# A change to a kernel

A Trainium2 kernel in Tile. Each change is traced through the code before it is run; then its result is given, and at the end why.

## The inputs

From the reference program:

~~~python
D_MODEL = 1024
BATCH = 1
SEQ = 1024
DEPTH = 1
DEC_BATCH = 8
DEC_SEQ = 4
PAST_LEN = 8192
PAGE_SIZE = 128
M_HEADS = 4
M_DK = D_MODEL // 8
M_DV = D_MODEL // 8
M_WIDTH = M_HEADS * M_DV
M_CHUNK = 128
A_HEADS = 8
A_KV_HEADS = 2
A_GROUP = A_HEADS // A_KV_HEADS
A_HEAD_DIM = 64
A_WIDTH = A_HEADS * A_HEAD_DIM
A_KV_WIDTH = A_KV_HEADS * A_HEAD_DIM
WINDOW = 128
ROT_DIM = A_HEAD_DIM // 4
ROPE_THETA = 500000.0
NORM_EPS = 1e-6
IN_SIZES = (M_HEADS * M_DK, M_HEADS * M_DK, M_WIDTH, M_HEADS, M_HEADS, M_WIDTH, M_WIDTH,
            A_WIDTH, A_KV_WIDTH, A_KV_WIDTH, A_WIDTH, D_MODEL, D_MODEL)
IN_COLS = sum(IN_SIZES)
kernel_name = 'hybrid_mlstm_swa_sink_step'
_drawn_inputs = setup_inputs
def setup_inputs(seed: int = 0) -> dict:
    key = jax.random.key(seed)
    ks = jax.random.split(key, 24)
    f32 = jnp.float32
    cw = min(WINDOW, PAST_LEN)
    nrm = lambda k, shape, s: jax.random.normal(k, shape, f32) * s
    b_f = jnp.linspace(3.0, 6.0, M_HEADS, dtype=f32)[None, :] + nrm(ks[17], (DEPTH, M_HEADS), 0.1)
    return {
        'x_prompt': nrm(ks[0], (BATCH, SEQ, D_MODEL), 1.0),
        'x_sample': nrm(ks[1], (DEC_BATCH, DEC_SEQ, D_MODEL), 1.0),
        'state_C': nrm(ks[2], (DEPTH, DEC_BATCH, M_HEADS, M_DK, M_DV), 1.0),
        'state_n': nrm(ks[3], (DEPTH, DEC_BATCH, M_HEADS, M_DK), 1.0),
        'state_m': jax.random.uniform(ks[4], (DEPTH, DEC_BATCH, M_HEADS), f32, 0.0, 2.0),
        'cache_k': nrm(ks[5], (DEPTH, DEC_BATCH, cw, A_KV_HEADS, A_HEAD_DIM), 1.0),
        'cache_v': nrm(ks[6], (DEPTH, DEC_BATCH, cw, A_KV_HEADS, A_HEAD_DIM), 1.0),
        'c_prompt': nrm(ks[7], (BATCH, D_MODEL), 1.0),
        'c_sample': nrm(ks[8], (DEC_BATCH, D_MODEL), 1.0),
        'w_ada': nrm(ks[9], (DEPTH, D_MODEL, 3 * D_MODEL), 0.5 * D_MODEL ** -0.5),
        'b_ada': nrm(ks[10], (DEPTH, 3 * D_MODEL), 0.02),
        'g_norm': 1.0 + nrm(ks[11], (DEPTH, D_MODEL), 0.02),
        'w_in': nrm(ks[12], (DEPTH, D_MODEL, IN_COLS), D_MODEL ** -0.5),
        'b_igate': nrm(ks[13], (DEPTH, M_HEADS), 0.1) - 1.0,
        'b_fgate': b_f,
        'g_mnorm': 1.0 + nrm(ks[14], (DEPTH, M_WIDTH), 0.02),
        'sinks': nrm(ks[15], (DEPTH, A_HEADS), 1.0),
        'w_m_out': nrm(ks[16], (DEPTH, M_WIDTH, D_MODEL), M_WIDTH ** -0.5),
        'w_a_out': nrm(ks[18], (DEPTH, A_WIDTH, D_MODEL), A_WIDTH ** -0.5),
        'w_out': nrm(ks[19], (DEPTH, D_MODEL, D_MODEL), D_MODEL ** -0.5),
        'g_final': 1.0 + nrm(ks[20], (D_MODEL,), 0.02),
    }
def setup_inputs(seed=0):
    import zlib
    import numpy as np
    out = dict(_drawn_inputs(seed))
    spreads = {}
    factors = {}
    for name, (base, spread) in spreads.items():
        noise = np.random.default_rng([zlib.crc32(name.encode()), seed]).standard_normal(out[name].shape)
        drawn = base * np.exp(spread * noise) if base else spread * noise
        out[name] = __import__('jax').numpy.asarray(drawn.astype(out[name].dtype))
    for name, factor in factors.items():
        out[name] = (out[name] * factor).astype(out[name].dtype)
    return out
~~~

## The kernel

This version passes the check below. Parts that the changes do not touch are left out, as marked.

~~~python
from contextlib import ExitStack
import numpy as np
import concourse.bacc as bacc
import concourse.bass as bass
import concourse.tile as tile
from concourse import mybir
from concourse.bass_utils import run_bass_kernel_spmd
F32 = mybir.dt.float32
F32R = mybir.dt.float32r
I32 = mybir.dt.int32
BF16 = mybir.dt.bfloat16
AF = mybir.ActivationFunctionType
ALU = mybir.AluOpType
AX = mybir.AxisListType
PSUM = bass.MemoryType.PSUM
DRAM = bass.MemoryType.DRAM
D = 1024
SEQ = 1024
NB = 8
NT = 4
NS = NB * NT
T = SEQ + NS
NH = 4
PAST = 8192
WIN = 128
EPS = 1e-6
NEG = -1e30
KT = D // 128
PIECES = ((0, 384), (384, 384), (768, 288))
GROUPS = ((0, 1, 2), (3, 4, 5), (6, 7))
C_ID, C_S9, C_TRI, C_CM, C_AM, C_TS, C_CS, C_RS, C_S32, C_BM = 0, 128, 137, 265, 393, 649, 681, 713, 745, 777
C_END = 785
def shape_constants():
# ... lines 34 to 41 left out
    s = np.arange(NS)
    ok = (s[:, None] // NT == s[None] // NT) & (s[:, None] <= s[None])
    c[:NS, C_TS:C_TS + NS] = ok
    c[:NS, C_CS:C_CS + NS] = np.where(ok, 0, NEG)
    c[:NH, C_RS:C_RS + NS] = np.where(s % NT == 0, NEG, 0)[None]
    for r in range(9):
        c[r::32, C_S9 + r] = 1
    for r in range(NS):
        c[r::32, C_S32 + r] = 1
    c[:NS, C_BM:C_BM + NB] = s[:, None] // NT == np.arange(NB)[None]
    inv = (f(500000.0) ** (-np.arange(0, 16, 2, dtype=f) / f(16))).astype(f)
    pos = np.concatenate([np.arange(SEQ), PAST + s % NT]).astype(f)
    ang = (pos[None, :] * inv[:, None]).astype(f)
    cs, sn = np.cos(ang).astype(f), np.sin(ang).astype(f)
# ... lines 56 to 62 left out
    r = np.arange(128)
    t = r % NT
    sm = np.full((128, 2, WIN + NS), NEG, f)
    for u in range(2):
        b = u * 4 + r // 32
        sm[:, u, :WIN] = np.where(np.arange(WIN)[None] > t[:, None], 0, NEG)
        sm[:, u, WIN:] = np.where((s[None] // NT == b[:, None]) & (s[None] % NT <= t[:, None]), 0, NEG)
    return c, rope, sm
def job_columns():
    o = np.cumsum([0, 512, 512, 512, 4, 4, 512, 512, 512, 128, 128, 512, 1024])
    mq, mk, mv, mi, mf, mo, mz, aq, ak, av, az, gm, ga = (int(v) for v in o)
    i = np.arange(128)
    pair = lambda g: (i // 64 * 4 + g) * 64 + i % 64
    cols = {("ak", 0): ak + i, ("av", 0): av + i}
    for g in range(4):
# ... lines 78 to 82 left out
    for d in range(KT):
        cols["ga", d] = ga + d * 128 + i
        cols["gm", d] = gm + d * 128 + i
    return cols, np.arange(mi, mi + 8), np.concatenate([pair(g) for g in range(4)])
JOBS = {n: i for i, n in enumerate(job_columns()[0])}
class Side:
    def __init__(self, limits):
        self.now = 0.0
        self.streams = {n: {"max": m, "gap": g, "wait": [], "live": [], "next": 0.0} for n, (m, g) in limits.items()}
    def add(self, stream, gen):
        self.streams[stream]["wait"].append(gen)
    def step(self, st, item):
        try:
            item[1] = self.now + next(item[0])
        except StopIteration:
            st["live"].remove(item)
    def tick(self):
        for st in self.streams.values():
            if st["wait"] and len(st["live"]) < st["max"] and self.now >= st["next"]:
                st["live"].append([st["wait"].pop(0), self.now])
                st["next"] = self.now + st["gap"]
            for item in list(st["live"]):
                if self.now >= item[1]:
                    self.step(st, item)
                    break
    def finish(self, *names):
        for n in names:
            st = self.streams[n]
            while st["wait"] or st["live"]:
                if not st["live"]:
                    st["live"].append([st["wait"].pop(0), self.now])
                item = st["live"][0]
                self.now = max(self.now, item[1])
                self.step(st, item)
def body(tc, a):
    nc = tc.nc
    with ExitStack() as ctx:
        cp = ctx.enter_context(tc.tile_pool(name="cp", bufs=1))
        sp = ctx.enter_context(tc.tile_pool(name="sp", bufs=1))
        ps = ctx.enter_context(tc.tile_pool(name="ps", bufs=1, space=PSUM))
        dp = ctx.enter_context(tc.tile_pool(name="dp", bufs=1, space=DRAM))
        def pg(shape, name):
            return ps.tile(shape, F32, tag="g", bufs=2, name=name)
        def pa(shape, name):
            return ps.tile(shape, F32, tag="a", bufs=2, name=name)
        def pb(shape, name):
            return ps.tile(shape, F32, tag="b", bufs=2, name=name)
        def po(shape, name):
            return ps.tile(shape, F32, tag="o", bufs=2, name=name)
        def zt(shape, name, dt=F32):
            return sp.tile(shape, dt, tag="z", bufs=20, name=name)
        def ht(shape, name, dt=F32):
            return sp.tile(shape, dt, tag="half", bufs=7, name=name)
        def sm(shape, name, bufs=3, dt=F32):
            return sp.tile(shape, dt, tag=name, bufs=bufs, name=name)
        V, S, G = nc.vector, nc.scalar, nc.gpsimd
        dma = nc.sync.dma_start
        side = Side({"m": (1, 0.0), "a": (2, 6.0), "x": (1, 0.0)})
        last_pe = [None]
        def in_order(ins):
            i = getattr(ins, "ins", ins)
            if last_pe[0] is not None:
                tc.add_manual_dep(i, last_pe[0].name, mybir.DependencyInfo(
                    mybir.DependencyClass.NoSync, mybir.DependencyReason.DATA), reason="order of the products")
            last_pe[0] = i
        def mm(out, lhsT, rhs, start, stop):
            n = int(np.prod(rhs.shape[1:]))
            side.now += max(n, 250) / 2400 if rhs.dtype == F32R else max(n * 4, 128) / 2400
            in_order(nc.tensor.matmul(out, lhsT, rhs, start=start, stop=stop))
        def tr(out, in_, idn):
            side.now += 0.11
            in_order(nc.tensor.transpose(out, in_, idn))
        def recip_sqrt(v, shape, name):
            yi = sm(shape, name + "_y", 2)
            w = sm(shape, name + "_w", 2)
            V.tensor_scalar(yi.bitcast(I32), v.bitcast(I32), 1, None, op0=ALU.logical_shift_right)
            V.tensor_scalar(yi.bitcast(I32), yi.bitcast(I32), -1, 0x5F3759DF, op0=ALU.mult, op1=ALU.add)
            V.tensor_scalar(v, v, -0.5, None, op0=ALU.mult)
            for _ in range(3):
                V.tensor_tensor(w, yi, yi, op=ALU.mult)
                V.tensor_tensor(w, w, v, op=ALU.mult)
                V.scalar_tensor_tensor(yi, w, 1.5, yi, op0=ALU.add, op1=ALU.mult)
            return yi
        cst = cp.tile([128, C_END], F32, name="cst")
        dma(cst[:, :C_TRI], a["cst"][:, :C_TRI])
        ident = cst[:, C_ID:C_ID + 128]
        tri = cst[:, C_TRI:C_TRI + 128]
        cmask = cst[:, C_CM:C_CM + 128]
        amask = cst[:, C_AM:C_AM + 256]
        ones = tri[:1]
        cT = ht([128, KT, 9], "cT")
        dma(cT, a["cT"])
        vec = cp.tile([128, 36], F32, name="vec")
        dma(vec, a["vec"])
        gmn, bada, gnorm = vec[:, 0:4], vec[:, 4:28], vec[:, 28:36]
        def load_x(p):
            kn = 2 if p < 2 else 3
            ts = []
            for k in range(0, KT, kn):
                m = min(kn, KT - k)
                t = zt([128, m, PIECES[p][1]], f"x{p}_{k}")
                dma(t, a[f"xT{p}"][:, k:k + m])
                ts += [t[:, i] for i in range(m)]
            return ts
        xT = [load_x(p) for p in range(3)]
        ct = ht([128, KT, 9], "ct")
        S.activation(ct, cT, AF.Tanh, scale=0.5)
        V.scalar_tensor_tensor(ct, ct, 1.0, cT, op0=ALU.add, op1=ALU.mult)
        c32 = cp.tile([128, KT, 32], F32, name="c32")
        V.memset(c32, 0.0)
        V.tensor_scalar(c32[:, :, 0:9], ct, 0.5, None, op0=ALU.mult)
        def ada_load(chunk, name):
            raws = []
            for kk in range(KT // 2):
                raw = zt([128, 2, 512], f"adar_{name}{kk}")
                dma(raw, a["w_ada"][chunk, :, 2 * kk:2 * kk + 2])
                raws.append(raw)
            return raws
        def ada_chunk(raws, name, done):
            acc = pb([128, 512], f"ada_{name}")
            for k in range(KT):
                j = 32 * (k % 4)
                mm(acc[j:j + 32], c32[:, k], raws[k // 2][:, k % 2], start=(k < 4), stop=(k >= 4))
                yield 1.0
            mS = ht([128, 512], f"adas_{name}")
            S.copy(mS, acc)
            yield 2.5
            tp = pb([128, 4, 9], f"adat_{name}")
            for j in range(4):
                mm(tp[:, j], mS[:, j * 128:(j + 1) * 128], cst[:, C_S9:C_S9 + 9], start=True, stop=True)
            done(tp)
        A = cp.tile([128, KT, 9], F32, name="A")
        B = cp.tile([128, KT, 9], F32, name="B")
        gateT = cp.tile([128, KT, 9], F32, name="gateT")
        b1 = cp.tile([128, KT], F32, name="b1")
        V.tensor_scalar(b1, bada[:, 8:16], 1.0, None, op0=ALU.add)
        V.tensor_scalar(gmn, gmn, 0.5, None, op0=ALU.mult)
        def bc9(v, j):
            return v[:, 4 * j:4 * j + 4].unsqueeze(2).to_broadcast((128, 4, 9))
        def scale_done(j):
            def f(tp):
                o = A[:, 4 * j:4 * j + 4]
                V.tensor_tensor(o, tp, bc9(b1, j), op=ALU.add)
                V.tensor_tensor(o, o, bc9(gnorm, j), op=ALU.mult)
            return f
        def shift_done(j):
            return lambda tp: V.tensor_tensor(B[:, 4 * j:4 * j + 4], tp, bc9(bada[:, 0:8], j), op=ALU.add)
        def gate_done(j):
            return lambda tp: V.tensor_tensor(gateT[:, 4 * j:4 * j + 4], tp, bc9(bada[:, 16:24], j), op=ALU.add)
        hh = sp.tile([128, KT, T], F32R, tag="hh", bufs=1, name="hh")
        hl = sp.tile([128, KT, T], F32R, tag="hl", bufs=1, name="hl")
        one = cp.tile([128, 128], F32, name="one")
        V.memset(one, 1.0)
        def x_sq(p):
            c0, n = PIECES[p]
            acc = po([128, 384], f"xs{p}")
            for k in range(KT):
                sq = ht([128, 384], "xsq")
                S.activation(sq[:, :n], xT[p][k], AF.Square)
                j = 32 * (k % 4)
                mm(acc[j:j + 32, :n], one[:, 0:32], sq[:, :n], start=(k < 4), stop=(k >= 4))
            sums = ht([128, 384], "xsum")
            S.copy(sums[:, :n], acc[:, :n])
            return sums
        def x_rs(ps_, sums):
            blocks = [(p, i, min(128, PIECES[p][1] - i * 128)) for p in ps_ for i in range(3)]
            nb = len(blocks)
            cols = pg([128, nb], f"xc{ps_[0]}")
            for j, (p, i, m) in enumerate(blocks):
                mm(cols[:m, j:j + 1], sums[p][:, i * 128:i * 128 + m], cst[:, C_S9:C_S9 + 1], start=True, stop=True)
            ssq = cp.tile([128, nb], F32, name=f"ssq{nb}")
            if m < 128:
                V.memset(ssq[:, nb - 1:nb], 1.0)
                V.tensor_scalar(ssq[:m, nb - 1:nb], cols[:m, nb - 1:nb], 1.0 / D, EPS, op0=ALU.mult, op1=ALU.add)
            full = nb - (m < 128)
            V.tensor_scalar(ssq[:, :full], cols[:, :full], 1.0 / D, EPS, op0=ALU.mult, op1=ALU.add)
            rs = recip_sqrt(ssq, [128, nb], f"xr{nb}")
            dgs = {p: ht([128, 384], f"xdg{p}") for p in ps_}
            for j, (p, i, m) in enumerate(blocks):
                V.tensor_scalar(dgs[p][:m, i * 128:i * 128 + m], ident[:m, :m], rs[:m, j:j + 1], None, op0=ALU.mult)
            return dgs
        def x_rows(p, dg):
            rows = (pa, pa, pg)[p]([128, 384], f"xb{p}")
            for i in range(3):
                m = min(128, PIECES[p][1] - i * 128)
                c = slice(i * 128, i * 128 + m)
                mm(rows[:, c], one[:m], dg[:m, c], start=True, stop=True)
            return rows
        def x_mul(p, rows, ks):
            for k in ks:
                V.tensor_tensor(xT[p][k], xT[p][k], rows[:, :PIECES[p][1]], op=ALU.mult)
        def h_part(k, p):
            c0, n = PIECES[p]
            m = n if p < 2 else 256
            x = xT[p][k]
            S.activation(x[:, :m], x[:, :m], AF.Identity, bias=B[:, k, 0:1], scale=A[:, k, 0:1])
            if p == 2:
                xv = x[:, 256:288].rearrange("p (b t) -> p b t", t=NT)
                bb = lambda m: m[:, k, 1:9].unsqueeze(2).to_broadcast((128, NB, NT))
                V.tensor_tensor(xv, xv, bb(A), op=ALU.mult)
                V.tensor_tensor(xv, xv, bb(B), op=ALU.add)
            V.tensor_copy(hh[:, k, c0:c0 + n], x)
            V.tensor_tensor(hl[:, k, c0:c0 + n], x, hh[:, k, c0:c0 + n].bitcast(F32), op=ALU.subtract)
        def weights(src, kn, name):
            raw = sp.tile([128, kn, 128], F32, tag="wr", bufs=2, name="wr_" + name)
            dma(raw, src)
            return raw, kn, name
        def split_weights(raw, kn, name, eng):
            lo = sp.tile([128, kn, 128], F32R, tag="wl", bufs=2, name="wl_" + name)
            hi = sp.tile([128, kn, 128], F32R, tag="wh", bufs=2, name="wh_" + name)
            S.copy(hi, raw)
            eng.tensor_tensor(lo, raw, hi.bitcast(F32), op=ALU.subtract)
            return hi, lo
        banks = [pg]
        def piece(w, rh, rl, kn, name, p, evac):
            wh, wl = w
            c0, n = PIECES[p]
            banks.append(banks.pop(0))
            acc = banks[-1]([128, 384], f"g_{name}{p}")
            o = acc[:, :n]
            for k in range(kn):
# ... lines 304 to 306 left out
                if k < kn - 1:
                    side.tick()
            evac(p, acc, c0, n)
            side.tick()
        h_hi = lambda k, c0, n: hh[:, k, c0:c0 + n]
        h_lo = lambda k, c0, n: hl[:, k, c0:c0 + n]
        ready, loaded = {}, {}
        def preload(n):
            if n[0] in ("w_mo", "w_ao"):
                loaded[n] = weights(a[n[0]][n[1]], 4, f"{n[0]}{n[1]}")
            else:
                loaded[n] = weights(a["w1"][JOBS[n]], KT, f"{n[0]}{n[1]}")
        def prefetch(n, eng=V):
            if n is not None and n not in ready:
                if n not in loaded:
                    preload(n)
                ready[n] = split_weights(*loaded.pop(n), eng)
        order = []
        def job_part(n, p, evac, rh=h_hi, rl=h_lo, kn=KT):
            piece(ready[n], rh, rl, kn, f"{n[0]}{n[1]}", p, evac)
        def job(n, evac, rh=h_hi, rl=h_lo, kn=KT):
            prefetch(n)
            i = order.index(n)
            prefetch(order[i + 1] if i + 1 < len(order) else None)
            for p in range(3):
                job_part(n, p, evac, rh, rl, kn)
            del ready[n]
        def gate_load():
            w = ht([128, KT, 32], "wg")
            G.memset(w, 0.0)
            dma(w[:, :, 0:8], a["wg"])
            bias = cp.tile([128, 8], F32, name="gbias")
            dma(bias[:, 0:4], a["b_igate"].to_broadcast((128, 4)))
            dma(bias[:, 4:8], a["b_fgate"].to_broadcast((128, 4)))
            return w, bias
        def gate_piece(w, zg, p):
            c0, n = PIECES[p]
            acc = pg([128, 384], f"gg{p}")
            for k in range(KT):
                j = 32 * (k % 4)
                mm(acc[j:j + 32, :n], w[:, k], xT[p][k], start=(k < 4), stop=(k >= 4))
            S.copy(zg[:, c0:c0 + n], acc[:, :n])
        st = {}
        def gates(zg, bias):
# ... lines 351 to 354 left out
            ig = cp.tile([128, 36], F32, name="ig")
            x = cp.tile([128, 36], F32, name="fx")
# ... lines 357 to 362 left out
            e = cp.tile([128, 36], F32, name="fe")
            S.activation(e, x, AF.Abs)
            S.activation(e, e, AF.Exp, scale=-1.0)
            r = cp.tile([128, 36], F32, name="fr")
            q = cp.tile([128, 36], F32, name="fq")
            lf = cp.tile([128, 36], F32, name="lf")
# ... lines 369 to 382 left out
            an = cp.tile([128, 36], F32, name="an")
# ... lines 384 to 395 left out
            aTs = cp.tile([NH, NS], F32, name="aTs")
            bTs = cp.tile([NH, NS], F32, name="bTs")
# ... lines 398 to 407 left out
            row = cp.tile([1, 64], F32, name="row")
            V.tensor_copy(row, rp[:1, 0:64])
            am, bl = row[:, 0:32], row[:, 32:64]
            d0 = cp.tile([1, 32], F32, name="d0")
            d1 = cp.tile([1, 32], F32, name="d1")
# ... lines 413 to 418 left out
            mn = cp.tile([1, 32], F32, name="mn")
            V.tensor_tensor_scan(mn, d0, d1, 0.0, ALU.add, ALU.max)
            dma(a["m_p"], mn.rearrange("p (h c) -> p h c", c=8)[:, :, 7])
            mr = cp.tile([1, 64], F32, name="mr")
# ... lines 423 to 430 left out
            bcs = cp.tile([128, 65], F32, name="bcs")
# ... lines 432 to 436 left out
            nmd = dp.tile([32, 128], F32, name="nmd")
            wid = dp.tile([32, 128], F32, name="wid")
            dma(nmd, nm)
            dma(wid, wi)
            wend = cp.tile([128, 32], F32, name="wend")
            V.tensor_tensor(wend, an[:, 0:32], bcs[:, 0:32], op=ALU.subtract)
            S.activation(wend, wend, AF.Exp)
            dec = cp.tile([128, 32], F32, name="dec")
# ... lines 445 to 451 left out
            fl = cp.tile([128, 32], F32, name="fl")
            V.tensor_copy(fl, fp[:, 0:32])
            m0 = cp.tile([NH, NB], F32, name="m0")
            dma(m0, a["m0T"])
            cms = cp.tile([NH, NS], F32, name="cms")
# ... lines 457 to 460 left out
            sx = cp.tile([NH, 3, NS], F32, name="sx")
# ... lines 462 to 467 left out
            mle = cp.tile([NH, NS], F32, name="mle")
# ... lines 469 to 472 left out
            sxd = dp.tile([NH, 3, NS], F32, name="sxd")
            dma(sxd, sx)
            sxb = cp.tile([128, NH, 3, NS], F32, name="sxb")
# ... lines 476 to 480 left out
            fls = cp.tile([NS, 8], F32, name="fls")
            V.tensor_copy(fls, fq[:NS, 0:8])
            wes = cp.tile([NS, 4], F32, name="wes")
# ... lines 484 to 486 left out
        at = {}
        shuf = [8, 9, 10, 11, 12, 13, 14, 15, 0, 1, 2, 3, 4, 5, 6, 7] + list(range(16, 32))
        def attention_begin():
# ... lines 490 to 495 left out
            at["sink"] = cp.tile([128, 2, 4], F32, name="sink")
            dma(at["sink"], a["sinks"].to_broadcast((128, 8)).rearrange("p (k g) -> p k g", g=4))
            at["qpad"] = cp.tile([128, NB, 2, 4, NT], F32, name="qpad")
            G.memset(at["qpad"], 0.0)
            at["kTs"] = cp.tile([128, NS], F32, name="kTs")
            at["vns"] = cp.tile([NS, 128], F32, name="vns")
            at["kns"] = cp.tile([NS, 128], F32, name="kns")
        def rope(x, c0, n):
            t = ht([128, 384], "ropet")[:, :n]
            V.stream_shuffle(t, x, shuf)
            V.tensor_tensor(t, t, at["sin"][:, c0:c0 + n], op=ALU.mult)
            G.tensor_tensor(x, x, at["cos"][:, c0:c0 + n], op=ALU.mult)
            V.tensor_tensor(x, x, t, op=ALU.add)
# ... lines 509 to 522 left out
        def ev_av(p, acc, c0, n):
            if p == 0:
                at["vT"] = zt([128, T], "vT")
            V.tensor_copy(at["vT"][:, c0:c0 + n], acc[:, :n])
        def kv_turn():
            kT, vT, vn, kns, vns = (at.pop(n) if n in ("kt2", "vT") else at[n] for n in ("kt2", "vT", "vn", "kns", "vns"))
            for u in range(2):
                tp = pb([128, 4, 128], f"vtp{u}")
                for j in range(4):
                    tr(tp[:, j], vT[:, (u * 4 + j) * 128:(u * 4 + j + 1) * 128], ident)
                S.copy(vn[:, u * 4:u * 4 + 4], tp)
                yield 6.0
            tp = pb([128, 3, 128], "kvtp")
            tr(tp[:, 0], kT[:, 128:256], ident)
            tr(tp[:NS, 1], kT[:, 256:288], ident)
            tr(tp[:NS, 2], vT[:, SEQ:T], ident)
            kl = ht([128, 128], "kl")
            V.tensor_copy(kl, tp[:, 0])
            V.tensor_copy(kns, tp[:NS, 1])
            V.tensor_copy(vns, tp[:NS, 2])
            dma(a["k_p"], kl)
            dma(a["v_p"], vn[:, 7])
            dma(a["k_s"][0:124], a["cache_k"][4:128])
            dma(a["v_s"][0:124], a["cache_v"][4:128])
            dma(a["k_s"][124:128].rearrange("t b e -> b t e"), kns)
            dma(a["v_s"][124:128].rearrange("t b e -> b t e"), vns)
# ... lines 549 to 606 left out
            def ev_q(p, acc, c0, n):
                q = ht([128, 384], "aq")
                S.activation(q[:, :n], acc[:, :n], AF.Copy, scale=0.125)
                rope(q[:, :n], c0, n)
                m = n if p < 2 else 256
                c = slice(c0, c0 + m)
                for kv, r in enumerate(half_rows):
                    S.copy(qk[kv][r, c], q[r, :m])
                    V.tensor_tensor(qk[kv][half_rows[1 - kv], c], q[r, :m], qk[kv][r, c].bitcast(F32), op=ALU.subtract)
                    if p == 2:
                        G.tensor_copy(at["qpad"][r, :, kv, g], q[r, 256:288].rearrange("p (b t) -> p b t", t=NT))
            def ev_z(p, acc, c0, n):
                t = ht([128, 384], "zt")
                S.activation(t[:, :n], acc[:, :n], AF.Tanh, scale=0.5)
                V.scalar_tensor_tensor(s[:, c0:c0 + n], t[:, :n], 1.0, acc[:, :n], op0=ALU.add, op1=ALU.mult)
# ... lines 622 to 626 left out
        def sample_attention():
# ... lines 628 to 630 left out
            sinkr = cp.tile([128, 1], F32, name="sinkr")
# ... lines 632 to 651 left out
            mx = cp.tile([128, 2], F32, name="mxs")
# ... lines 653 to 655 left out
            nmx = cp.tile([128, 4], F32, name="nmxs")
            V.tensor_scalar(nmx[:, 0:2], mx, -1.0, None, op0=ALU.mult)
            V.tensor_scalar(nmx[:, 2:4], nmx[:, 0:2], sinkr, None, op0=ALU.add)
            den = cp.tile([128, 2], F32, name="dens")
# ... lines 660 to 686 left out
        qs = cp.tile([128, NH, NS], F32, name="qs")
        ks = cp.tile([128, NH, NS], F32, name="ks")
        vs = cp.tile([128, NH, NS], F32, name="vs")
        def factors(dot, fl_, ssq, shape, name):
            den = sm(shape, name + "den", 2)
            V.scalar_tensor_tensor(den, dot, -1.0, dot, op0=ALU.mult, op1=ALU.max)
            V.tensor_tensor(den, den, fl_, op=ALU.max)
            V.reciprocal(den, den)
            v = sm(shape, name + "v", 2)
            V.tensor_tensor(v, den, den, op=ALU.mult)
            V.tensor_tensor(v, v, ssq, op=ALU.mult)
            V.tensor_scalar(v, v, 1.0 / 128, EPS, op0=ALU.mult, op1=ALU.add)
            r = recip_sqrt(v, shape, name + "r")
            V.tensor_tensor(den, den, r, op=ALU.mult)
            return den
        def head_jobs(h):
            q = zt([128, SEQ], f"mq{h}")
            k = zt([128, SEQ], f"mk{h}")
            v = zt([128, SEQ], f"mv{h}")
            def keep(dst, smp, scale, eng):
                def ev(p, acc, c0, n):
                    m = n if p < 2 else 256
                    for o, i in ((dst[:, c0:c0 + m], acc[:, :m]),) + (((smp[:, h], acc[:, 256:288]),) if p == 2 else ()):
                        if eng == "v":
                            V.tensor_copy(o, i)
                        else:
                            S.activation(o, i, AF.Copy, scale=scale)
                return ev
# ... lines 715 to 718 left out
            def ev_o(p, acc, c0, n):
                S.activation(gt[:, c0:c0 + n], acc[:, :n], AF.Tanh, scale=0.5)
            def ev_z(p, acc, c0, n):
                t = ht([128, 384], "mzt")
                S.activation(t[:, :n], acc[:, :n], AF.Tanh, scale=0.5)
                V.scalar_tensor_tensor(t[:, :n], t[:, :n], 1.0, acc[:, :n], op0=ALU.add, op1=ALU.mult)
                go = gt[:, c0:c0 + n]
                V.scalar_tensor_tensor(go, go, 1.0, t[:, :n], op0=ALU.add, op1=ALU.mult)
# ... lines 727 to 731 left out
        def head(h, q, k, v, gt):
            an, wend, dec, fl = st["an"], st["wend"], st["dec"], st["fl"]
            C = [None]
# ... lines 735 to 763 left out
            def stage_b(p):
# ... lines 765 to 767 left out
                S_ = pa([128, 3, 128], f"S{h}_{p}")
# ... lines 769 to 803 left out
            def stage_d(p):
                cs = GROUPS[p]
                m = len(cs)
                c0, w = cs[0] * 128, m * 128
                ns = w_.pop(p)
                ty = pb([128, 3, 128], f"ty{h}_{p}")
                for i in range(m):
                    tr(ty[:, i], ns[:, i, 0:128], ident)
                V.scalar_tensor_tensor(gt[:, c0:c0 + w], ty[:, :m].rearrange("p c e -> p (c e)"), gmn[:, h:h + 1],
                                       gt[:, c0:c0 + w], op0=ALU.mult, op1=ALU.mult)
# ... lines 814 to 820 left out
        def sample_head(h):
# ... lines 822 to 836 left out
            S_ = pa([128, NS], f"sS{h}")
# ... lines 838 to 849 left out
            V.tensor_tensor(vf, vn.unsqueeze(1).to_broadcast((NS, NB, 129)),
                            wm.unsqueeze(2).to_broadcast((NS, NB, 129)), op=ALU.mult)
            vm = zt([96, NB, 129], f"vm{h}", F32R)
            S.copy(vm[0:32], vf)
            V.tensor_tensor(vm[32:64], vf, vm[0:32].bitcast(F32), op=ALU.subtract)
            V.tensor_copy(vm[64:96], vf)
            yield 9.0
            num = po([128, 129], f"sn{h}")
            for b in range(NB):
                j = b % 4 * 32
                mm(num[j:j + 32], qf[:, b * NS:(b + 1) * NS], Cs[:, b], start=(b < 4), stop=(b >= 4 and j > 0))
            mm(num[:NS], et, vn, start=False, stop=True)
            ns4 = ht([128, 129], "sns4")
            S.copy(ns4, num)
            G.tensor_tensor(Cs, Cs, sxb[:, h, 2, 0:NB].unsqueeze(2).to_broadcast((128, NB, 129)), op=ALU.mult)
            yield 0.0
            Cf, vmf = Cs.rearrange("p b e -> p (b e)"), vm.rearrange("p b e -> p (b e)")
            for b0 in range(0, 1032, 344):
                up = pa([128, 344], f"sU{h}_{b0}")
                mm(up, kn, vmf[:, b0:b0 + 344], start=True, stop=True)
                V.tensor_tensor(Cf[:, b0:b0 + 344], Cf[:, b0:b0 + 344], up, op=ALU.add)
                yield 3.0
            dma(a["C_s"][h], Cs[:, :, 0:128])
            dma(a["n_s"][:, h], Cs[:, :, 128])
            tot = po([128, 129], f"st{h}")
            mm(tot[:NS], cst[:, C_S32:C_S32 + NS], ns4, start=True, stop=True)
            ns = ht([NS, 129], "sns")
            S.copy(ns, tot[:NS])
# ... lines 878 to 881 left out
            V.tensor_scalar(ns[:, 0:128], ns[:, 0:128], f, None, op0=ALU.mult)
            yield 13.0
            ty = pb([128, NS], f"sty{h}")
            tr(ty, ns[:, 0:128], ident[:NS, :NS])
            ys = ym[h][:, SEQ:T]
            V.scalar_tensor_tensor(ys, ty, gmn[:, h:h + 1], ys, op0=ALU.mult, op1=ALU.mult)
        def split(y, name):
            his, los = [], []
            for k in range(4):
                hi = zt([128, T], f"{name}h{k}", F32R)
                lo = zt([128, T], f"{name}l{k}", F32R)
                S.copy(hi, y[k])
                V.tensor_tensor(lo, y[k], hi.bitcast(F32), op=ALU.subtract)
                his.append(hi)
                los.append(lo)
                y[k] = None
            return his, los
        u = [None] * KT
        ts = {}
        def gate_job(gname, d):
            ts[gname, d] = tt = []
            def ev(p, acc, c0, n):
                t = ht([128, 384], f"{gname}t{d}_{p}")
                S.activation(t[:, :n], acc[:, :n], AF.Tanh, scale=0.5)
                tt.append(t)
            job((gname, d), ev)
        def att_out(d, y):
            u[d] = zt([128, T], f"u{d}")
            tt = ts.pop(("ga", d))
            job(("w_ao", d), lambda p, acc, c0, n: V.scalar_tensor_tensor(
                u[d][:, c0:c0 + n], tt[p][:, :n], 1.0, acc[:, :n], op0=ALU.add, op1=ALU.mult),
                lambda k, c0, n: y[0][k][:, c0:c0 + n], lambda k, c0, n: y[1][k][:, c0:c0 + n], 4)
        def mem_out(d, y):
            tt = ts.pop(("gm", d))
            def ev(p, acc, c0, n):
                t, us = tt[p][:, :n], u[d][:, c0:c0 + n]
                V.scalar_tensor_tensor(t, t, 1.0, acc[:, :n], op0=ALU.add, op1=ALU.mult)
                (G if d > 5 else V).tensor_tensor(us, us, t, op=ALU.add)
            job(("w_mo", d), ev, lambda k, c0, n: y[0][k][:, c0:c0 + n], lambda k, c0, n: y[1][k][:, c0:c0 + n], 4)
        order += [("ak", 0), ("av", 0)]
        for h in range(NH):
            order += [(n, h) for n in ("aq", "az", "mq", "mk", "mv", "mo", "mz")]
        for gn, wn in (("ga", "w_ao"), ("gm", "w_mo")):
            for d in range(KT - 2):
                order += [(gn, d), (wn, d)]
            order += [(gn, KT - 2), (gn, KT - 1), (wn, KT - 2), (wn, KT - 1)]
        def run(gen):
            for _ in gen:
                pass
        steps = lambda g, n: [next(g, None) for _ in range(n)]
        def pair(ks, p, accs):
            c0, n = PIECES[p]
            for k in ks:
                for job_, acc in zip(order[:2], accs):
                    wh, wl = ready[job_]
                    o = acc[:, :n]
                    mm(o, wh[:, k], h_hi(k, c0, n), start=(k == 0), stop=False)
                    mm(o, wh[:, k], h_lo(k, c0, n), start=False, stop=False)
                    mm(o, wl[:, k], h_hi(k, c0, n), start=False, stop=(k == KT - 1))
        def pair_end(p, accs):
            c0, n = PIECES[p]
            ev_ak(p, accs[0], c0, n)
            ev_av(p, accs[1], c0, n)
        half = range(4), range(4, KT)
        sc0 = ada_chunk(ada_load(2, "sc0"), "sc0", scale_done(0))
        sh0 = ada_chunk(ada_load(0, "sh0"), "sh0", shift_done(0))
        preload(order[0])
        preload(order[1])
        sc1 = ada_chunk(ada_load(3, "sc1"), "sc1", scale_done(1))
        sh1 = ada_chunk(ada_load(1, "sh1"), "sh1", shift_done(1))
        sums = {0: x_sq(0)}
        dgs = x_rs((0,), sums)
        sums[1] = x_sq(1)
        rows = {0: x_rows(0, dgs[0])}
        x_mul(0, rows[0], range(KT))
        sums[2] = x_sq(2)
        dgs.update(x_rs((1, 2), sums))
        steps(sc0, 9)
        for p in (1, 2):
            rows[p] = x_rows(p, dgs[p])
        x_mul(1, rows[1], half[0])
        run(sc0)
        x_mul(2, rows[2], half[0])
        prefetch(order[0], G)
        run(sh0)
        acc = [(pg([128, 384], "g_ak0"), pg([128, 384], "g_av0")),
               (po([128, 384], "g_ak1"), pa([128, 384], "g_av1")),
               (pa([128, 384], "g_ak2"), po([128, 384], "g_av2"))]
        for k in half[0]:
            h_part(k, 0)
            if k == 0:
                prefetch(order[1])
        pair(half[0], 0, acc[0])
        for k in half[0]:
            h_part(k, 1)
        x_mul(1, rows[1], half[1])
        steps(sc1, 9)
        pair(half[0], 1, acc[1])
        for k in half[0]:
            h_part(k, 2)
        run(sc1)
        steps(sh1, 9)
        x_mul(2, rows[2], half[1])
        pair((0, 1), 2, acc[2])
        run(sh1)
        pair((2, 3), 2, acc[2])
        attention_begin()
        wg, gbias = gate_load()
        preload(order[2])
        dma(cst[:, C_TRI:], a["cst"][:, C_TRI:])
        for p in range(3):
            for k in half[1]:
                h_part(k, p)
            if p == 1:
                prefetch(order[2])
            if p:
                pair_end(p - 1, acc[p - 1])
            pair(half[1], p, acc[p])
        pair_end(2, acc[2])
        zg = zt([128, T], "zg")
        for p in range(3):
            gate_piece(wg, zg, p)
        side.add("m", gates(zg, gbias))
        side.add("a", kv_turn())
        gbs = []
        def gate_rows():
            gbs.append(zt([128, D], "gbc", F32))
            gbs.append(zt([128, D], "gsb", F32))
            for k in range(KT):
                lp = ht([128, 160], "glp")
                V.tensor_copy(lp[:, 0:128], gateT[:, k, 0:1].to_broadcast((128, 128)))
                V.tensor_copy(lp[:, 128:160].rearrange("p (b t) -> p b t", t=NT),
                              gateT[:, k, 1:9].unsqueeze(2).to_broadcast((128, NB, NT)))
                yield 8.0
                gp = pb([128, 256], f"gbp{k}")
                mm(gp[:, 0:128], lp[:, 0:128], ident, start=True, stop=True)
                mm(gp[:NS, 128:256], lp[:, 128:160], ident, start=True, stop=True)
                S.activation(gbs[0][:, k * 128:(k + 1) * 128], gp[:, 0:128], AF.Copy, scale=0.25)
                S.activation(gbs[1][:NS, k * 128:(k + 1) * 128], gp[:NS, 128:256], AF.Copy, scale=0.25)
                yield 6.0
        def ada_gate():
            for j in range(2):
                raws = ada_load(4 + j, f"ga{j}")
                yield 10.5
                yield from ada_chunk(raws, f"ga{j}", gate_done(j))
        for h in range(NH):
            if h == 1:
                side.add("x", ada_gate())
            queries(h)
            if h == NH - 1:
                side.add("a", sample_attention())
            head_jobs(h)
        yax = ymx = None
        for n, d in order[2 + 7 * NH:2 + 7 * NH + 2 * KT]:
            if n == "ga":
                gate_job("ga", d)
            else:
                if d == 0:
                    side.finish("a", "x")
                    yax = split(ya, "ya")
                att_out(d, yax)
        rest = order[2 + 7 * NH + 2 * KT:]
        for n, d in rest[:-2]:
            if n == "gm":
                gate_job("gm", d)
            else:
                if d == 0:
                    side.finish("m")
                    banks[:] = [pg, pg, pa, pa]
                    ymx = split(ym, "ym")
                if d == 1:
                    side.add("x", gate_rows())
                mem_out(d, ymx)
        side.finish("x")
        gbc, gsb = gbs
        for n in rest[-2:]:
            prefetch(n)
        wo_h = sp.tile([128, KT, D], F32R, tag="hh", bufs=1, name="wo_h")
        wo_l = sp.tile([128, KT, D], F32R, tag="hl", bufs=1, name="wo_l")
        for k in range(KT):
            raw = zt([128, D], f"wo{k}") if k % 2 else sp.tile([128, D], F32, tag="wr", bufs=2, name=f"wo{k}")
            dma(raw, a["w_out"][k * 128:(k + 1) * 128])
            S.copy(wo_h[:, k], raw)
            (G if k in (2, 5) else V).tensor_tensor(wo_l[:, k], raw, wo_h[:, k].bitcast(F32), op=ALU.subtract)
        for n, d in rest[-2:]:
            mem_out(d, ymx)
        gf = zt([128, D], "gf", F32)
        dma(gf, a["g_final"].to_broadcast((128, D)))
        def residual(tb, n):
            xb = zt([128, D], f"xr{tb}", F32)
            dma(xb[:n], a["x_prompt"][tb * 128:tb * 128 + 128] if tb < 8 else a["x_sample"])
            return xb
        def add_part(xb, src, gb, n, cf, ss):
            t = ht([128, 512], "fot")[:n, :cf.stop - cf.start]
            V.tensor_tensor(t, src, gb[:n, cf], op=ALU.mult)
            V.tensor_tensor(xb[:n, cf], xb[:n, cf], t, op=ALU.add)
            jk = ht([128, 512], "fjk", BF16)
            S.activation(jk[:n, :cf.stop - cf.start], xb[:n, cf], AF.Square, accum_out=ss)
        def last_norm(tb, xb, n, ss, parts):
# ... lines 1081 to 1085 left out
            r = recip_sqrt(v[:n], [n, 1], f"fr{n}")
            yo = a["y_p"][tb * 128:tb * 128 + 128] if tb < 8 else a["y_s"]
            lo, hi = slice(0, 512), slice(512, D)
            if tb == 7:
                V.tensor_tensor(xb[:n, lo], xb[:n, lo], gf[:n, lo], op=ALU.mult)
                S.activation(xb[:n, lo], xb[:n, lo], AF.Copy, scale=r)
            else:
                V.scalar_tensor_tensor(xb[:n, lo], xb[:n, lo], r, gf[:n, lo], op0=ALU.mult, op1=ALU.mult)
            dma(yo[:, lo], xb[:n, lo])
            V.scalar_tensor_tensor(xb[:n, hi], xb[:n, hi], r, gf[:n, hi], op0=ALU.mult, op1=ALU.mult)
            dma(yo[:, hi], xb[:n, hi])
        def sample_rows():
            xb = residual(8, NS)
            acc = [po([128, 512], f"fo8_{f}") for f in range(2)]
            for kq in range(0, KT, 4):
                raws = []
                for k in range(kq, kq + 4):
                    raws.append(zt([128, D], f"wos{k}"))
                    dma(raws[-1], a["w_out"][k * 128:(k + 1) * 128])
                yield
                for f in range(2):
                    for j in range(4):
                        mm(acc[f][32 * j:32 * j + 32], u[kq + j][:, SEQ:T], raws[j][:, f * 512:f * 512 + 512],
                           start=(kq == 0), stop=(kq > 0))
            ss = sm([128, 3], "fss", 2)
            for f in range(2):
                t = ht([128, 512], "fo8s")[:NS]
                S.copy(t, acc[f][0:32])
                for j in (32, 64, 96):
                    V.tensor_tensor(t, acc[f][j:j + 32], t, op=ALU.add)
                add_part(xb, t, gsb, NS, slice(f * 512, f * 512 + 512), ss[:NS, f:f + 1])
            last_norm(8, xb, NS, ss, (0, 1))
        rows8 = sample_rows()
        for tb in range(8):
# ... lines 1120 to 1123 left out
            uh = sp.tile([128, KT, 128], F32R, tag="wh", bufs=2, name=f"uh{tb}")
            ul = sp.tile([128, KT, 128], F32R, tag="wl", bufs=2, name=f"ul{tb}")
# ... lines 1126 to 1129 left out
            ss = sm([128, 3], "fss", 2)
            parts = ((0, 512), (512, 256), (768, 256)) if tb == 7 else ((0, 512), (512, 512))
            for f, (p0, pn) in enumerate(parts):
                cf = slice(p0, p0 + pn)
                acc = pg([128, 512], f"fo{tb}_{f}")
                o = acc[:, :pn]
                for k in range(KT):
                    mm(o, uh[:, k], wo_h[:, k, cf], start=(k == 0), stop=False)
                    mm(o, uh[:, k], wo_l[:, k, cf], start=False, stop=False)
                    mm(o, ul[:, k], wo_h[:, k, cf], start=False, stop=(k == KT - 1))
                add_part(xb, o, gbc, 128, cf, ss[:, f:f + 1])
            last_norm(tb, xb, 128, ss, parts)
OUTS = {
    "y_p": (SEQ, D), "y_s": (NS, D), "C_p": (NH, 128, 128), "n_p": (128, NH), "m_p": (1, NH),
    "k_p": (128, 128), "v_p": (128, 128), "C_s": (NH, 128, NB, 128), "n_s": (128, NH, NB), "m_s": (NH, NB),
    "k_s": (128, NB, 128), "v_s": (128, NB, 128),
}
def lay_out(i):
    f = np.ascontiguousarray
    cols, gcols, arows = job_columns()
    w = np.asarray(i["w_in"])[0]
    tiles = lambda m, kn: m.reshape(kn, 128, -1, 128).transpose(2, 1, 0, 3)
    cst, rope, smask = shape_constants()
    c = np.concatenate([np.asarray(i["c_prompt"]), np.asarray(i["c_sample"])])
    sinks = np.asarray(i["sinks"])[0]
    r = np.arange(128)
    x = np.concatenate([np.asarray(i["x_prompt"])[0], np.asarray(i["x_sample"]).reshape(NS, D)])
    xt = x.T.reshape(8, 128, T).transpose(1, 0, 2)
    d = {
        "xT0": xt[:, :, 0:384], "xT1": xt[:, :, 384:768], "xT2": xt[:, :, 768:T],
        "cst": cst, "rope": rope, "smask": smask,
        "vec": np.concatenate([np.asarray(i["g_mnorm"])[0].reshape(4, 128).T,
                               np.asarray(i["b_ada"])[0].reshape(24, 128).T,
                               np.asarray(i["g_norm"])[0].reshape(8, 128).T], 1),
        "cT": c.T.reshape(8, 128, 9).transpose(1, 0, 2),
        "x_prompt": np.asarray(i["x_prompt"])[0], "x_sample": np.asarray(i["x_sample"]).reshape(NS, D),
        "w_ada": np.asarray(i["w_ada"])[0].reshape(8, 128, 6, 512).transpose(2, 1, 0, 3),
        "w1": tiles(w[:, np.concatenate(list(cols.values()))], 8),
        "wg": w[:, gcols].reshape(8, 128, 8).transpose(1, 0, 2),
        "w_ao": tiles(np.asarray(i["w_a_out"])[0][arows], 4),
        "w_mo": tiles(np.asarray(i["w_m_out"])[0], 4),
        "w_out": np.asarray(i["w_out"])[0],
        "b_igate": np.asarray(i["b_igate"]), "b_fgate": np.asarray(i["b_fgate"]),
        "sinks": np.asarray(i["sinks"]), "sink_rows": sinks[r % 32 // 4][:, None],
        "g_final": np.asarray(i["g_final"])[None],
        "m0T": np.asarray(i["state_m"])[0].T,
        "state_C": np.asarray(i["state_C"])[0].transpose(1, 2, 0, 3),
        "state_n": np.asarray(i["state_n"])[0].transpose(2, 1, 0),
        "cache_k": np.asarray(i["cache_k"])[0].reshape(NB, 128, 128).transpose(1, 0, 2),
        "cache_v": np.asarray(i["cache_v"])[0].reshape(NB, 128, 128).transpose(1, 0, 2),
    }
    return {k: f(v) for k, v in d.items()}
def build(d):
    nc = bacc.Bacc("TRN2", target_bir_lowering=False, num_devices=1)
    aps = {}
    for k, v in d.items():
        aps[k] = nc.dram_tensor(k, v.shape, mybir.dt.from_np(v.dtype), kind="ExternalInput").ap()
    for k, s in OUTS.items():
        aps[k] = nc.dram_tensor(k, s, F32, kind="ExternalOutput").ap()
    with tile.TileContext(nc) as tc:
        body(tc, aps)
    return nc
def unpack(r):
    kv = lambda t: np.ascontiguousarray(t.transpose(1, 0, 2)).reshape(1, NB, 128, 2, 64)
    f = np.ascontiguousarray
    return (
        r["y_p"].reshape(1, SEQ, D), r["y_s"].reshape(NB, NT, D),
        r["C_p"].reshape(1, 1, NH, 128, 128), f(r["n_p"].T).reshape(1, 1, NH, 128), r["m_p"].reshape(1, 1, NH),
        r["k_p"].reshape(1, 1, 128, 2, 64), r["v_p"].reshape(1, 1, 128, 2, 64),
        f(r["C_s"].transpose(2, 0, 1, 3))[None], f(r["n_s"].transpose(2, 1, 0))[None], f(r["m_s"].T)[None],
        kv(r["k_s"]), kv(r["v_s"]),
    )
def kernel(**inputs):
    d = lay_out(inputs)
    nc = build(d)
    r = run_bass_kernel_spmd(nc, [d], core_ids=[0])
    return unpack(r.results[0])
~~~

## The check

Each version is built for the chip and then run in the instruction-level simulator with its race detector on. The run must end, and the outputs must be finite and agree with the reference within bounds. A version can fail by a data race, a semaphore race, a deadlock, NaN or inf, wrong values, a read of memory that it has not written, or a refusal by the build. The simulator fills memory that was never written with NaN and refuses most reads of bytes that still belong to an earlier tile. Tile gives a tile its slot at its first write; tiles of one tag take their slots in the order in which the code first writes them, while other ready work may be reordered; a deadlock over slots is found when the kernel is built.

## Change 1, to the kernel above

~~~diff
--- before.py
+++ after.py
@@ -145,9 +145,9 @@
                 tc.add_manual_dep(i, last_pe[0].name, mybir.DependencyInfo(
                     mybir.DependencyClass.NoSync, mybir.DependencyReason.DATA), reason="order of the products")
             last_pe[0] = i
-        def mm(out, lhsT, rhs, start, stop):
+        def mm(out, lhsT, rhs, start, stop, share=1):
             n = int(np.prod(rhs.shape[1:]))
-            side.now += max(n, 250) / 2400 if rhs.dtype == F32R else max(n * 4, 128) / 2400
+            side.now += max(n, 250) / 2400 if rhs.dtype == F32R else max(n * 4 // share, 128) / 2400
             in_order(nc.tensor.matmul(out, lhsT, rhs, start=start, stop=stop))
         def tr(out, in_, idn):
             side.now += 0.11
@@ -172,9 +172,9 @@
         ones = tri[:1]
         cT = ht([128, KT, 9], "cT")
         dma(cT, a["cT"])
-        vec = cp.tile([128, 36], F32, name="vec")
+        vec = cp.tile([128, 28], F32, name="vec")
         dma(vec, a["vec"])
-        gmn, bada, gnorm = vec[:, 0:4], vec[:, 4:28], vec[:, 28:36]
+        gmn, bada, gnorm = vec[:, 0:4], vec[:, 4:20], vec[:, 20:28]
         def load_x(p):
             kn = 2 if p < 2 else 3
             ts = []
@@ -198,22 +198,24 @@
                 dma(raw, a["w_ada"][chunk, :, 2 * kk:2 * kk + 2])
                 raws.append(raw)
             return raws
-        def ada_chunk(raws, name, done):
+        def ada_rows(raws, name, mS):
             acc = pb([128, 512], f"ada_{name}")
-            for k in range(KT):
-                j = 32 * (k % 4)
-                mm(acc[j:j + 32], c32[:, k], raws[k // 2][:, k % 2], start=(k < 4), stop=(k >= 4))
-                yield 1.0
-            mS = ht([128, 512], f"adas_{name}")
+            for k0 in (0, 4):
+                for k in range(k0, k0 + 4):
+                    j = 32 * (k % 4)
+                    mm(acc[j:j + 32], c32[:, k], raws[k // 2][:, k % 2], start=(k < 4), stop=(k >= 4), share=4)
+                yield 2.0
             S.copy(mS, acc)
             yield 2.5
+        def ada_chunk(raws, name, done):
+            mS = ht([128, 512], f"adas_{name}")
+            yield from ada_rows(raws, name, mS)
             tp = pb([128, 4, 9], f"adat_{name}")
             for j in range(4):
                 mm(tp[:, j], mS[:, j * 128:(j + 1) * 128], cst[:, C_S9:C_S9 + 9], start=True, stop=True)
             done(tp)
         A = cp.tile([128, KT, 9], F32, name="A")
         B = cp.tile([128, KT, 9], F32, name="B")
-        gateT = cp.tile([128, KT, 9], F32, name="gateT")
         b1 = cp.tile([128, KT], F32, name="b1")
         V.tensor_scalar(b1, bada[:, 8:16], 1.0, None, op0=ALU.add)
         V.tensor_scalar(gmn, gmn, 0.5, None, op0=ALU.mult)
@@ -227,8 +229,6 @@
             return f
         def shift_done(j):
             return lambda tp: V.tensor_tensor(B[:, 4 * j:4 * j + 4], tp, bc9(bada[:, 0:8], j), op=ALU.add)
-        def gate_done(j):
-            return lambda tp: V.tensor_tensor(gateT[:, 4 * j:4 * j + 4], tp, bc9(bada[:, 16:24], j), op=ALU.add)
         hh = sp.tile([128, KT, T], F32R, tag="hh", bufs=1, name="hh")
         hl = sp.tile([128, KT, T], F32R, tag="hl", bufs=1, name="hl")
         one = cp.tile([128, 128], F32, name="one")
@@ -956,7 +956,7 @@
         x_mul(0, rows[0], range(KT))
         sums[2] = x_sq(2)
         dgs.update(x_rs((1, 2), sums))
-        steps(sc0, 9)
+        steps(sc0, 3)
         for p in (1, 2):
             rows[p] = x_rows(p, dgs[p])
         x_mul(1, rows[1], half[0])
@@ -975,12 +975,12 @@
         for k in half[0]:
             h_part(k, 1)
         x_mul(1, rows[1], half[1])
-        steps(sc1, 9)
+        steps(sc1, 3)
         pair(half[0], 1, acc[1])
         for k in half[0]:
             h_part(k, 2)
         run(sc1)
-        steps(sh1, 9)
+        steps(sh1, 3)
         x_mul(2, rows[2], half[1])
         pair((0, 1), 2, acc[2])
         run(sh1)
@@ -1003,27 +1003,36 @@
             gate_piece(wg, zg, p)
         side.add("m", gates(zg, gbias))
         side.add("a", kv_turn())
-        gbs = []
+        gbs, gate_sums = [], []
         def gate_rows():
-            gbs.append(zt([128, D], "gbc", F32))
-            gbs.append(zt([128, D], "gsb", F32))
-            for k in range(KT):
-                lp = ht([128, 160], "glp")
-                V.tensor_copy(lp[:, 0:128], gateT[:, k, 0:1].to_broadcast((128, 128)))
-                V.tensor_copy(lp[:, 128:160].rearrange("p (b t) -> p b t", t=NT),
-                              gateT[:, k, 1:9].unsqueeze(2).to_broadcast((128, NB, NT)))
-                yield 8.0
-                gp = pb([128, 256], f"gbp{k}")
-                mm(gp[:, 0:128], lp[:, 0:128], ident, start=True, stop=True)
-                mm(gp[:NS, 128:256], lp[:, 128:160], ident, start=True, stop=True)
-                S.activation(gbs[0][:, k * 128:(k + 1) * 128], gp[:, 0:128], AF.Copy, scale=0.25)
-                S.activation(gbs[1][:NS, k * 128:(k + 1) * 128], gp[:NS, 128:256], AF.Copy, scale=0.25)
-                yield 6.0
+            pick = cp.tile([128, 160], F32, name="pick")
+            s9 = cst[:, C_S9:C_S9 + 9]
+            V.tensor_copy(pick[:, 0:128], s9[:, 0:1].to_broadcast((128, 128)))
+            V.tensor_copy(pick[:, 128:160].rearrange("p (b t) -> p b t", t=NT),
+                          s9[:, 1:9].unsqueeze(2).to_broadcast((128, NB, NT)))
+            sums = [ht([128, 512], f"gs{j}") for j in range(2)]
+            for t, src in zip(sums, gate_sums):
+                dma(t, src)
+            for name, n, c in (("gbc", 128, slice(0, 128)), ("gsb", NS, slice(128, 160))):
+                gb = zt([128, D], name, F32)
+                gbs.append(gb)
+                dma(gb[:n], a["b_gate"].to_broadcast((n, D)))
+                V.tensor_scalar(gb[:n], gb[:n], 0.25, None, op0=ALU.mult)
+                yield 4.0
+                for j in range(2):
+                    o = gb[:n, j * 512:(j + 1) * 512]
+                    gp = pb([128, 512], f"{name}{j}")
+                    mm(gp[:n], pick[:, c], sums[j], start=True, stop=True)
+                    V.scalar_tensor_tensor(o, gp[:n], 0.25, o, op0=ALU.mult, op1=ALU.add)
+                    yield 4.0
         def ada_gate():
             for j in range(2):
                 raws = ada_load(4 + j, f"ga{j}")
                 yield 10.5
-                yield from ada_chunk(raws, f"ga{j}", gate_done(j))
+                mS = ht([128, 512], f"adas_ga{j}")
+                yield from ada_rows(raws, f"ga{j}", mS)
+                gate_sums.append(dp.tile([128, 512], F32, name=f"gsum{j}"))
+                dma(gate_sums[j], mS)
         for h in range(NH):
             if h == 1:
                 side.add("x", ada_gate())
@@ -1159,10 +1168,11 @@
         "xT0": xt[:, :, 0:384], "xT1": xt[:, :, 384:768], "xT2": xt[:, :, 768:T],
         "cst": cst, "rope": rope, "smask": smask,
         "vec": np.concatenate([np.asarray(i["g_mnorm"])[0].reshape(4, 128).T,
-                               np.asarray(i["b_ada"])[0].reshape(24, 128).T,
+                               np.asarray(i["b_ada"])[0, :2 * D].reshape(16, 128).T,
                                np.asarray(i["g_norm"])[0].reshape(8, 128).T], 1),
         "cT": c.T.reshape(8, 128, 9).transpose(1, 0, 2),
         "x_prompt": np.asarray(i["x_prompt"])[0], "x_sample": np.asarray(i["x_sample"]).reshape(NS, D),
+        "b_gate": np.asarray(i["b_ada"])[:, 2 * D:],
         "w_ada": np.asarray(i["w_ada"])[0].reshape(8, 128, 6, 512).transpose(2, 1, 0, 3),
         "w1": tiles(w[:, np.concatenate(list(cols.values()))], 8),
         "wg": w[:, gcols].reshape(8, 128, 8).transpose(1, 0, 2),
~~~

### Trace

1. Hunks in order.
 - `mm` gains `share`, which enters only `side.now`.
 - `vec` shrinks from 36 to 28 columns, with slices 0:4, 4:20 and 20:28.
 - `ada_chunk` is split. `ada_rows` does the products into a "b" bank and the copy into `mS` (tag "half"), with three yields. `ada_chunk` adds the transposing products.
 - `gateT` and `gate_done` are removed.
 - The `steps` counts go from 9 to 3.
 - `gate_rows` is rewritten with `pick` (cp, 640 B), two "half" tiles `gs0/gs1`, the z tiles `gbc/gsb`, and "b" banks.
 - `ada_gate` stores `mS` to the DRAM tiles `gsum0/gsum1`.
 - `lay_out` trims `vec` and adds `b_gate`.

2. `vec` columns. The host gives 4 + 16 + 8 = 28. `b_ada[0,:2048].reshape(16,128).T` puts shift in bada 0:8 and scale in 8:16. `b1` reads `bada[:, 8:16]` and `shift_done` reads `bada[:, 0:8]`. The only printed reader of 16:24 was `gate_done`, which is gone. `gnorm` at 20:28 matches.

3. Step counts. Does `steps(sc0, 3)` stop where 9 did? Before, there were eight yields of 1.0 and then the copy with yield 2.5, which makes nine. Now k=0..3 then yield, k=4..7 then yield, copy then yield: three. The next resumption allocates `tp` in both versions. `mS = ht(...)` now runs before the products, but a slot is taken at the first write, still `S.copy(mS, acc)`, so the half tag's write order is kept.

4. Products in `ada_rows`. k=0 goes to quadrant 0 with start, k=3 to quadrant 96 with start; k=4 adds into quadrant 0 and k=7 into 96 with stop. Each start clears only the bank × its own quadrant, as the Trainium skill's PSUM page states, so the four groups do not clear each other. All 128 rows are written because `c32` has 32 columns, zeroed first. `mS` is therefore complete and finite.

5. Gate values. `c[r::32, C_S9 + r] = 1` puts ones on rows r, r+32, r+64 and r+96 of column r. `pick[:, 0:128]` repeats column 0, so the product gives each output row the sum of rows 0, 32, 64, 96: the prompt's projection. Column 128+4b+t uses `s9[:, 1+b]`, the sample b, matching row order b*4+t. The old result was 0.25*(projection + bias). The new one sets gb = 0.25*bias, then `o = gp*0.25 + o`. Chunks 4 and 5 are columns 2048..3071, and `b_gate` is `b_ada[:, 2*D:]`, shape (1,1024). j=0 covers 0:512 and j=1 covers 512:1024. The values agree.

6. Are the new names written before being read? The `cst` columns 128:137 lie inside the first load, `cst[:, :C_TRI]` with C_TRI = 137; the later load starts at 137. `gate_sums` is filled by `ada_gate`, and `side.finish("a", "x")` at the first `w_ao` runs that generator to its end, so both stores are in the program. `gate_rows` is added only at `gm` d=1. `zip(sums, gate_sums)` then has two pairs. Local `sums` hides the outer dict only inside the generator.

7. DRAM order. `dma(gate_sums[j], mS)` and `dma(t, src)` share a queue, and the Trainium skill's DMA page says one queue does not order a dependent pair; a completion wait is needed. These are Tile tiles from `dp`, whose read-after-write is tracked and given its semaphore, over the full [128,512]. Could gsum0 and gsum1 share one slot of `bufs=1`? Their explicit names differ, and `ssq{nb}` is likewise named per call. Separate tags follow from that.

8. Operand legality. The matmul has lhsT [128,128] or [128,32], rhs [128,512] fp32, output 2048 B = one bank. `scalar_tensor_tensor` has one PSUM input and one SBUF input, both at partition 0, with in-place output of the same pattern. GpSimd touches no PSUM here. `to_broadcast((n, D))` on the (1,1024) input has the form of the `g_final` load.

9. "half" slots (7). `gs0/gs1` now stay live across yields. At the end, `gm` 6 and 7 hold six tiles together; 6 + 2 = 8 would exceed 7. Does `gate_rows` last that long? Resumptions come at about 0, 4, 8, 12, 16 and 20 µs of `side.now`, plus roughly 0.85 per product, so the last read of `gs1` comes near 23. A `w_mo` job costs 12*(0.16+0.16+0.12) = 5.3 and a `gm` job 10.6. From d=1: w1 ends at 5.3, gm2 at 15.9, w2 at 21.1, and gm3 starts. `gm` 6 starts only after w5, near 68. So the live peak is 2 + 3, perhaps a few more in overlap, and every earlier `tt` is consumed by a product before the next job's. Even a strict rotation of seven slots meets only gm2's three and one or so of gm3's before release. No cycle.

10. "b" banks: `gp` is taken, written and evacuated between yields; "m" and "a" are finished by then, so two slots are enough. In `ada_gate`, `acc` spans two yields instead of eight and no `tp` follows, so pressure drops.

11. z slots. `gbc` is first written at the start and `gsb` two resumptions later; both were held before too. With 8 `u` and 8 `ymx` tiles that makes 18 of 20. `ada_gate`'s second load of four raws moves earlier, since the pacing is shorter. Its overlap with head tiles depends on `queries` and `head`, partly left out; each raw is now held for a shorter time.

12. Space. cp gains 640 and loses 288 plus 32, about +320 B. The printed large tags sum near 190 KB, with cp near 15 KB; the left-out tiles prevent a total. The growth is small.

13. Rows of `gsb`: only [:32] is written, and `sample_rows` reads `gsb[:n]` with n = NS. `gbc, gsb = gbs` follows `side.finish("x")`, when both are appended in that order.

14. Weighing. No printed line leads to a failure. The riskiest new access is the load of `gsum` back into `gs0/gs1`, closed by `side.finish("a", "x")` for program order and by tracked tile dependencies for completion. The remaining doubts are the shifted interleaving of the raws among hidden z tiles, and a tight SBUF total. The forecast is a pass.

Verdict before the run: it passes the check (chance of passing: 85 in 100).

### Result

The version passed the check. It also gave the right result on a Trainium2 chip.

## Why change 1 passed

A near version deadlocked:

~~~text
DeadlockException: Deadlock detected!
Tile wh_w_mo0_6910 (needed by I-6911, InstTensorCopy from kernel.py::293) is waiting for a slot of tag 'wh' of pool 'sp' (bufs=2); all of that tag's slots are held by wh_gm0_6862, wh_w_ao7_6813.
Tile u7_6858 (needed by I-6878, InstTensorScalarPtr from kernel.py::911) is waiting for a slot of tag 'z' of pool 'sp' (bufs=20); all of that tag's slots are held by gsums_1804, mg0_1579, mg1_2808, mg2_3967, mg3_5215, u0_5609, u1_5896, u2_6085, u3_6272, u4_6447, u5_6586, u6_6809, yah0_5593, yah1_5597, yah2_5601, yah3_5605, yal0_5594, yal1_5598, yal2_5602, yal3_5606.
[cut]
~~~

From that version to this one:

~~~diff
--- before.py
+++ after.py
@@ -1011,4 +1011,7 @@
             V.tensor_copy(pick[:, 128:160].rearrange("p (b t) -> p b t", t=NT),
                           s9[:, 1:9].unsqueeze(2).to_broadcast((128, NB, NT)))
+            sums = [ht([128, 512], f"gs{j}") for j in range(2)]
+            for t, src in zip(sums, gate_sums):
+                dma(t, src)
             for name, n, c in (("gbc", 128, slice(0, 128)), ("gsb", NS, slice(128, 160))):
                 gb = zt([128, D], name, F32)
@@ -1020,5 +1023,5 @@
                     o = gb[:n, j * 512:(j + 1) * 512]
                     gp = pb([128, 512], f"{name}{j}")
-                    mm(gp[:n], pick[:, c], gate_sums[j], start=True, stop=True)
+                    mm(gp[:n], pick[:, c], sums[j], start=True, stop=True)
                     V.scalar_tensor_tensor(o, gp[:n], 0.25, o, op0=ALU.mult, op1=ALU.add)
                     yield 4.0
@@ -1026,9 +1029,9 @@
             for j in range(2):
                 raws = ada_load(4 + j, f"ga{j}")
-                if j == 0:
-                    both = zt([128, 2, 512], "gsums")
-                    gate_sums.extend(both[:, i] for i in range(2))
                 yield 10.5
-                yield from ada_rows(raws, f"ga{j}", gate_sums[j])
+                mS = ht([128, 512], f"adas_ga{j}")
+                yield from ada_rows(raws, f"ga{j}", mS)
+                gate_sums.append(dp.tile([128, 512], F32, name=f"gsum{j}"))
+                dma(gate_sums[j], mS)
         for h in range(NH):
             if h == 1:
~~~

The place that decides is pool tag `"z"`, with `bufs=20`, when `att_out` first writes `u7`. By the near version's slot list, `mg0` to `mg3` (4), `u0` to `u6` (7) and the `yah`/`yal` tiles (8) hold 19 slots there, so `u7` takes the last one.

The near version kept both gate sums in `both = zt([128, 2, 512], "gsums")`. It was written by the `ada_gate` generator, added at `h == 1`, and read only in `gate_rows`, added at `w_mo` `d == 1`. That made 20 held and `u7` the 21st. Likely, `wh_w_ao7` stays held because its products are evacuated into `u7`, and `gsums` cannot be released because its reader comes after jobs that are themselves blocked. The `wh_w_mo0` line is then the consequence.

Here `mS` is a short-lived `ht` tile, and `dma(gate_sums[j], mS)` parks the sum in a `dp` DRAM tile. `dma(t, src)` brings it back into `gs0`/`gs1` only once `gate_rows` runs. No z slot is held in between.

The deciding rule comes from the code and the message: a slot stays taken from first write to last access, so tiles of one tag that have to be live at once, because no holder's last access can run before the waiting first write, must not exceed `bufs`.

The trace in hindsight. The forecast was right, but on incomplete grounds. Step 7 found the DRAM parking sound, yet no step asked what holding the sums on chip until `gate_rows` would cost. Step 11's "18 of 20" is right for `gate_rows` (8 `u`, 8 `ymx`, `gbc`, `gsb`) but misses the fuller moment at `u7`, 20 of 20 with this change.

Step 9 is false in "plus roughly 0.85 per product": `item[1] = self.now + next(item[0])` reads `self.now` before the products, so deadlines lie 4.0 after each start, plus tick delay. Its conclusion stands. Step 11 is false in "two resumptions later": after the one that writes `gbc`, two resumptions do its products for `j` 0 and 1, and `gsb` is first written in the third. Step 6's "`gm` d=1" is also wrong: `side.add("x", gate_rows())` stands in the `else` branch, so it runs at `w_mo` d=1. Neither slip changes the verdict.

Step 7's separate DRAM tags were inferred from names, and step 11's raws rested on left-out lines. The pass shows that neither doubt, nor step 12's unfinished SBUF total, does harm in this build.

To carry over. When a change carries a result from an early phase to a late one, count the live tiles of its tag at the fullest moment in between, not only where the result is written or read.
